# A change to a kernel

A Trainium2 kernel in raw Bass. Each change is traced through the code before it is run; then its result is given, and at the end why.

## The inputs

From the reference program:

~~~python
D_MODEL = 1024
BATCH = 1
SEQ = 512
DEPTH = 1
RET_HEADS = 4
RET_QK_DIM = 128
RET_V_DIM = 256
RET_CHUNK = 128
RET_QK_WIDTH = RET_HEADS * RET_QK_DIM
RET_V_WIDTH = RET_HEADS * RET_V_DIM
ROPE_BASE = 10000.0
SGU_GROUPS = 4
SGU_GROUP_DIM = 256
SGU_CHUNK = 128
SGU_WIDTH = SGU_GROUPS * SGU_GROUP_DIM
IN_WIDTHS = (RET_QK_WIDTH, RET_QK_WIDTH, RET_V_WIDTH, RET_V_WIDTH, SGU_WIDTH, SGU_WIDTH, D_MODEL, D_MODEL)
IN_WIDTH = 7168
IN_SPLITS = (512, 1024, 2048, 3072, 4096, 5120, 6144)
PEER_HEADS = 8
PEER_N_KEYS = 128
PEER_N_EXPERTS = PEER_N_KEYS * PEER_N_KEYS
PEER_KEY_DIM = 256
PEER_HALF = PEER_KEY_DIM // 2
PEER_TOPK = 16
PEER_TOKEN_BLOCK = 128
N_MOD = 6
EPS = 1e-6
_first_inputs = first_inputs
_narrow_inputs = first_inputs
DEPTH_2 = 2
CTX_LEN = 256
GRID_W = 64
BLOCK = 128
WINDOW = 128
NEG_INF = -1e30
H_A = 8
HKV_A = 2
G_A = H_A // HKV_A
HD_A = 64
SCALE_A = HD_A ** -0.5
H_B = 8
Q_LORA = 384
KV_LORA = 256
NOPE_B = 64
ROPE_B = 32
V_B = 64
W_C = 512
def setup_inputs(seed=0):
    out = dict(first_inputs(seed))
    for name, value in second_inputs(seed + 1).items():
        if name != "x":
            out[name + "_2"] = value
    return out
def setup_inputs(seed=0):
    import zlib
    import numpy as np
    out = dict(_drawn_inputs(seed))
    spreads = {}
    factors = {'c_2': 2.751,
     'ctx_2': 42.282,
     'c_ctx_2': 41.87,
     'b_mod_2': 8.0,
     'g_pre_2': 8.0,
     'g_post_2': 8.0,
     'sink_2': 8.0,
     'g_qa_2': 64.0,
     'w_qb_2': 37.139,
     'g_kva_2': 64.0,
     'w_kvb_2': 36.604,
     'conv_w_2': 2.753}
    for name, (base, spread) in spreads.items():
        noise = np.random.default_rng([zlib.crc32(name.encode()), seed]).standard_normal(out[name].shape)
        drawn = base * np.exp(spread * noise) if base else spread * noise
        out[name] = jnp.asarray(drawn.astype(out[name].dtype))
    for name, factor in factors.items():
        out[name] = (out[name] * factor).astype(out[name].dtype)
    return out
~~~

## The kernel

This version passes the check below. Parts that the changes do not touch are left out, as marked.

~~~python
import numpy as np
import concourse.bass as bass
from concourse import mybir
from contextlib import ExitStack
P = 128
D = 1024
T = 512
C = 256
A = T + C
KD = D // P
TX, TA = T // P, A // P
EPS = 1e-6
# ... lines 13 to 16 left out
LAYERS = 2
# ... lines 18 to 24 left out
RING = 8
QUAD, QUADS = 32, 4
SPREAD = (1, 2, 3, 0)
SLOTS = 4
# ... lines 29 to 35 left out
TB = 16
# ... lines 37 to 42 stand in the diff
AHEAD, STEP, WIDE = 11, 7, 7
# ... lines 44 to 74 left out
CONSTS = [("ident", 128), ("perm128", 128), ("permA", 128), ("iota128", 128)]
# ... lines 76 to 81 left out
        self.jobs, self.by_key, self.ranks = [], {}, {"A": 0, "V": 0}
        self.chunks, self.free, self.chunk_at = [], [], {}
        self.splits, self.split_at, self.split_of, self.limit, self.look = [], {}, {}, np.inf, LOOK
        self.summing, self.mods, self.in_bank = {}, [None] * MODS0, {}
    def chunk(self, key, what, split=True):
        n = len(self.chunks)
        self.chunk_at[key] = n
# ... lines 89 to 97 left out
    def job(self, key, owner, frees=(), bank=None):
        j = Job()
        j.key, j.owner, j.fill, j.rank = key, owner, len(self.jobs), self.ranks[owner]
        j.bank = j.fill % RING if bank is None else bank
        j.before = self.in_bank.get(j.bank)
# ... lines 103 to 106 left out
        assert key not in self.by_key
        self.by_key[key] = j
# ... lines 109 to 123 left out
def make_plan():
    p = Plan()
    def lin(key, what, owner, n, cols=("x",)):
        for f in range(n):
            p.chunk((key, f), (*what, f))
            for c in cols:
                p.job((key, f, c), owner, [(key, f)] if c == cols[-1] else [])
    def rows(key, what, owner, beside, means=False):
        for pair in range(4):
# ... lines 133 to 140 left out
    def spreads(key):
        for g in SPREAD:
            p.job((*key, "to", g), "V" if g in SPREAD[2:] else "A")
# ... lines 144 to 174 left out
    for name, at in (("g_ret", 2048), ("u", 3072)):
# ... lines 176 to 185 left out
    for gate, at, name in (("gate_a", 5120, "ret_out"), ("gate_b", 6144, "sgu_out")):
# ... lines 187 to 228 left out
    for l in range(LAYERS):
        upd = l < LAYERS - 1
# ... lines 231 to 238 left out
        p.job((("latkv", l), 0, "c"), "A")
# ... lines 240 to 247 stand in the diff
        p.job(("krb", l, "c"), "A")
        if l == 0:
            latents("lat", "qlb", 0)
# ... lines 251 to 256 stand in the diff
        p.limit += QL - 1 + l
# ... lines 258 to 382 left out
        for f in range(4):
            for name, owner in (("cc", "A"), ("uc", "V"), ("bc", "V"), ("zc", "A")):
# ... lines 385 to 390 stand in the diff
            for f in range(8):
                p.look = LOOK + (f >= 6)
                p.chunk((("wo", l), f), ("w_o", l, f))
# ... lines 394 to 396 left out
                if f == 1:
                    spreads(("post", l, "c"))
                if f == 3:
                    p.job(("pre", l + 1, "c"), "A")
# ... lines 401 to 410 stand in the diff
    return p
class Counts:
    def __init__(self, eng, plan):
        self.eng, self.plan = eng, plan
        self.made, self.taken, self.last = {}, {}, None
    def at(self, sem, value):
        assert value > 0
        return value
    def inc(self, sem):
        self.made[sem.name] = self.made.get(sem.name, 0) + 1
        self.last = sem
        return 1
    def own(self):
        return self.last, self.at(self.last, self.made[self.last.name])
    def next(self, sem, n=1):
        self.taken[sem.name] = self.taken.get(sem.name, 0) + n
        return self.at(sem, self.taken[sem.name])
    def filling(self, filled, key):
        return self.at(filled, self.plan.by_key[key].fill + 1)
    def reading(self, sem, key):
        return self.at(sem, self.plan.by_key[key].rank + 1)
    def loaded(self, w_loaded, n):
        return w_loaded[n % SLOTS], 16 * (n // SLOTS + 1)
    def emptied(self, filled, v_used, n):
        c = self.plan.splits[n - SLOTS]
        return (v_used, self.plan.summing[c]) if c in self.plan.summing else (filled, self.plan.free[c])
def build(nc, plan, d, out):
    f32, u32, i32 = mybir.dt.float32, mybir.dt.uint32, mybir.dt.int32
# ... lines 439 to 444 stand in the diff
    ctx = ExitStack()
    with ctx:
        def sb(name, shape, dt=f32):
            return ctx.enter_context(nc.sbuf_tensor(name, shape, dt))
        vec = sb("vec", [P, NVEC])
        consts = {n: sb(n, [P, w]) for n, w in CONSTS}
# ... lines 451 to 457 left out
        post = sb("post", [P, LAYERS, 2, KD])
        rt0 = -(-nc.sbuf_base // 32) * 32
        rt = sb("rt", [P, A])
        rk = sb("rk", [P, A])
        cond = nc.alloc_sbuf_tensor_at("cond", [P, D], f32, offset=rt0 + 4 * T)
        tab = sb("tab", [P, 4096])
# ... lines 464 to 471 left out
        def place(name, at, *dims, dt=f32):
            assert at + int(np.prod(dims)) <= POOL, name
            return nc.alloc_sbuf_tensor_at(name, [P, *dims], dt, offset=pool0 + 4 * at)
        WR = place("WR", 0, SLOTS, KD, P)
        WH, WL = place("WH", 4096, SLOTS, KD, P, dt=f32r), place("WL", 8192, SLOTS, KD, P, dt=f32r)
        X0 = 12288
        bank = [ctx.enter_context(nc.psum_tensor(f"bank{b}", [P, 512], f32)) for b in range(RING)]
        def sem(name):
            return ctx.enter_context(nc.semaphore(name))
        filled = sem("filled")
        act_read, dve_read = sem("act_read"), sem("dve_read")
        act_step, dve_step = sem("act_step"), sem("dve_step")
# ... lines 484 to 500 left out
        sgu_loaded, sub_loaded, out_done = sem("sgu_loaded"), sem("sub_loaded"), sem("out_done")
# ... lines 502 to 519 left out
        t_full, t_hi, t_split = sem("t_full"), sem("t_hi"), sem("t_split")
        x_kept, x_back = sem("x_kept"), sem("x_back")
        res_ready = sem("res_ready")
# ... lines 523 to 529 left out
        cr_ready, ch_high, ch_ready = sem("cr_ready"), sem("ch_high"), sem("ch_ready")
# ... lines 531 to 536 stand in the diff
        def col(t, tt):
            return t[:, tt * P:(tt + 1) * P]
# ... lines 539 to 589 left out
        H2 = {"x": (Hxh, Hxl), "c": (Hch, Hcl)}
        B0 = X0 + 12288
        X2 = place("X2", B0 + 14336, KD, A)
# ... lines 593 to 613 left out
        y2h, y2l = place("y2h", B0 + 3072, 4, A, dt=f32r), place("y2l", B0 + 6144, 4, A, dt=f32r)
        SG, SG2 = place("SG", B0 + 19200, 2, A), place("SG2", B0 + 6144, 2, A)
        C1, ZP = place("C1", B0 + 15360, 2, A), place("ZP", B0 + 16896, 2, A + 4)
# ... lines 617 to 622 stand in the diff
                for n_, t_ in (("A", SrowA), ("B", SrowB))}
# ... lines 624 to 632 left out
        def own_cols(c):
            return slice(0, T if c == "x" else C)
# ... lines 635 to 637 left out
        def _(sp):
# ... lines 639 to 704 left out
            for c in range(2, NK):
                load(v0 + c)
                if c == XT_FROM:
                    sp.wait_ge(filled, k.filling(filled, ("U", NK - 1)))
                    sp.wait_ge(xt_stored, 16)
                if 0 <= c - XT_FROM < 2 * KD and (c - XT_FROM) % 2 == 0:
                    j = (c - XT_FROM) // 2
                    sp.dma_start(X1[:, j, :], xt_dram[:, j, :]).then_inc(xt_back, 16)
# ... lines 713 to 715 left out
                if 2 <= t < NK // KPT and part < GATE_PARTS:
# ... lines 717 to 722 stand in the diff
            pool.wait_ge(sgu_loaded, 64)
            nc.gpsimd.affine_select(out=ws, in_=ws, pattern=[[0, 4], [1, P]], compare_op=ALU.is_ge,
                                           fill=0.0, base=0, channel_multiplier=-1).then_inc(ws_ready, k.inc(ws_ready))
# ... lines 726 to 758 left out
        def _(pe):
# ... lines 760 to 764 left out
            def halves(key):
                n = plan.split_at[key]
                pe.wait_ge(w_split, k.at(w_split, n + 1))
                return WH[:, n % SLOTS, :, :], WL[:, n % SLOTS, :, :]
            def three(a, b):
                return [(a[0], b[0]), (a[1], b[0]), (a[0], b[1])]
# ... lines 771 to 780 left out
                def calls(b):
                    for n, (a, r) in enumerate(pairs):
                        if tiles is not None and n % per == 0:
                            pe.wait_ge(tiles, k.next(tiles))
                        yield nc.tensor.matmul(b[0:rows, out_cols], a, r, start=n == 0, stop=n == len(pairs) - 1)
# ... lines 786 to 798 left out
            def linear(key, chunk, src, cols, rows=P, tiles=None):
                wh, wl = halves(chunk)
                pairs = []
                for j in range(KD):
                    pairs += three((wh[:, j, 0:rows], wl[:, j, 0:rows]), [h[:, j, cols] for h in src])
                product(key, slice(0, cols.stop - cols.start), pairs, rows, tiles, 3)
# ... lines 805 to 821 left out
            def two_chunks(parts, src, cols):
                banks = []
                for key, _ in parts:
                    before = plan.by_key[key].before
                    free = act_read if before.owner == "A" else dve_read
                    pe.wait_ge(free, k.reading(free, before.key))
                    banks.append(bank[plan.by_key[key].bank][:, 0:cols.stop - cols.start])
                for tiles in ((0, 1, 2), (3, 4, 5), (6, 7)):
                    for i, (_, chunk) in enumerate(parts):
                        wh, wl = halves(chunk)
                        for j in tiles:
                            if i == 0:
                                pe.wait_ge(t_split, k.next(t_split))
                            for n, (a, r) in enumerate(three((wh[:, j, :], wl[:, j, :]), [h[:, j, cols] for h in src])):
# ... lines 836 to 841 stand in the diff
            H1 = (Hh, Hl)
            def token_rows(key, means=None):
                for pair in range(4):
# ... lines 845 to 848 left out
                    s0 = plan.split_at[(key, 2 * pair)] % SLOTS
# ... lines 850 to 855 left out
            def sum_squares(key, src, n, w, ready=sq_ready):
                q = w // QUADS
                def calls(b):
# ... lines 859 to 865 left out
            def spread_norm(key, r_, w):
                pe.wait_ge(norm_ready, k.next(norm_ready))
                for g in SPREAD:
                    p0 = slice(QUAD * g, QUAD * (g + 1))
                    product((*key, "to", g), slice(0, w // QUADS), [(ones[p0, :], r_[p0, 0:w // QUADS])])
# ... lines 871 to 878 left out
                def calls(b):
                    for i in range(KD):
                        p0 = QUAD * (i % QUADS)
                        yield nc.tensor.matmul(b[p0:p0 + QUAD, 0:256], cvec[:, i, :], wvec[j][:, i, :],
                                               start=i < QUADS, stop=i >= KD - QUADS)
# ... lines 884 to 886 left out
                def calls(b):
                    for i in range(2):
                        yield nc.tensor.matmul(b[:, i:i + 1], mrow[:, j % 2, i * P:(i + 1) * P], V("fold"),
                                               start=True, stop=True)
# ... lines 891 to 912 left out
                    def calls(b, h=h, e=e):
                        for jt in range(TX):
                            yield nc.tensor.matmul(
                                b[:, jt * P:T], Vr[:, jt, h * RET_DV + e * P:h * RET_DV + (e + 1) * P],
                                ST[:, h % 2, jt, jt * P:T], start=jt == 0, stop=jt == TX - 1)
# ... lines 918 to 949 left out
                def calls(b, f=f):
                    for n in range(TX):
                        yield nc.tensor.matmul(col(b, n), SV[:, n, f * P:(f + 1) * P], ws[:, f // 2, :],
                                               start=True, stop=True)
# ... lines 954 to 976 left out
                        def calls(b, half=half):
                            for j in range(4):
                                yield nc.tensor.transpose(col(b, j), col(XW[:, 4 * half + j, :], SPARSE),
                                                          consts["ident"][:, :])
# ... lines 981 to 983 left out
                    def calls(b, f=f - 1):
                        for t in range(TX):
                            yield nc.tensor.matmul(col(b, t), col(Q2[:, f % 2, :], t), sub[:, f, :],
                                                   start=True, stop=True)
# ... lines 988 to 993 left out
                def calls(b):
                    for t in range(4):
                        yield nc.tensor.matmul(col(b, t), hotB[:, n % HOTS, t, :], hotA[:, n % HOTS, t, :],
                                               start=True, stop=True)
# ... lines 998 to 1000 left out
                def calls(b):
                    for n, src in enumerate((kk1, kk2, gg)):
                        yield nc.tensor.transpose(col(b, n), src.rearrange("p a b -> p (a b)"), consts["ident"][:, :])
# ... lines 1004 to 1027 left out
                nc.tensor.transpose(bank[sums[dd].bank][:, TN:T], acc[:, 0, dd * P:(dd + 1) * P], consts["ident"][:, :])\
                    .then_inc(filled, 1)
            def first_sums():
# ... lines 1031 to 1037 left out
                for n, j in enumerate(V_ORDER):
                    pe.wait_ge(sq_ready, k.next(sq_ready))
                    on = dict(start=n == 0, stop=n == KD - 1)
                    for g in range(QUADS):
                        last = nc.tensor.matmul(bp[QUAD * g:QUAD * (g + 1), 0:q], gw[:, j, :],
                                                X2W[:, j, g * q:(g + 1) * q], **on)
                    if n == KD - 1:
                        last.then_inc(filled, 1)
                    for g in range(QUADS):
                        last = nc.tensor.matmul(bf[QUAD * g:QUAD * (g + 1), 0:q], ones[:, 0:QUAD],
                                                X2W[:, j, g * q:(g + 1) * q], **on)
                    if n == KD - 1:
                        last.then_inc(filled, 1)
            for l in range(LAYERS):
                upd = l < LAYERS - 1
                xc = ("x", "c") if upd else ("x",)
                def latent(key, f, c):
                    linear(((key, l), f, c), ((key, l), f), H2[c], own_cols(c))
                def rotary_key(c):
# ... lines 1057 to 1066 stand in the diff
                if l == 0:
# ... lines 1068 to 1073 stand in the diff
                    for _ in values_c:
                        pass
                def queries_a():
                    for i in range(6):
# ... lines 1078 to 1082 left out
                        if i:
                            f = KEY_FIRST[i - 1]
                            pe.wait_ge(act_read, k.reading(act_read, ("qa", l, f, "x")))
# ... lines 1086 to 1092 left out
                        def calls(b, tiles=tiles, c=c):
                            for n, t in enumerate(tiles):
                                vt = col(vT[:, 0, :], t) if upd or c == "x" else col(vc, t - TX)
                                yield nc.tensor.transpose(col(b, n), vt, consts["ident"][:, :])
# ... lines 1097 to 1103 left out
                            def calls(b, t0=t0, t1=t1):
                                for t in range(t0, t1):
                                    yield nc.tensor.transpose(col(b, t - t0), col(Srow[kind][u % 4], t),
                                                              consts["ident"][:, :])
# ... lines 1108 to 1134 left out
                            pe.wait_ge(act_read, k.reading(act_read, ("T", "A", l, 2 * j + 1, 1 if len(tiles) > 4 else 0)
                                                           if j else ("vat", l, "c")))
                            def calls(b, j=j, tiles=tiles):
                                for n_, t in enumerate(tiles):
                                    for s in range(2):
                                        r_ = slice(HDA * s, HDA * (s + 1))
                                        yield nc.tensor.matmul(b[r_, 0:P], vA[:, t, r_], PTA[j % 2][:, s, n_, :],
                                                               start=n_ == 0, stop=n_ == len(tiles) - 1)
# ... lines 1143 to 1179 left out
                            pe.wait_ge(act_read, k.reading(act_read, ("T", "B", l, 2 * j + 1, 1 if len(tiles) > 4 else 0)))
# ... lines 1181 to 1196 left out
                            def calls(bk, c=c, f=f):
                                for n_, t in enumerate(range(0, TX) if c == "x" else range(TX, TA)):
                                    yield nc.tensor.transpose(col(bk, n_), col(spread_at(f), t),
                                                              consts["ident"][:, :])
# ... lines 1201 to 1247 left out
                for f in range(4):
# ... lines 1249 to 1254 stand in the diff
                    q = n_ // QUADS
                    def calls(b):
                        for n, (tile, ready) in enumerate(((OS[:, 0, xcols(c)], os_summed), (OS[:, KD - 1, xcols(c)], sq_ready))):
                            pe.wait_ge(ready, k.next(ready))
                            for g in range(QUADS):
                                yield nc.tensor.matmul(b[QUAD * g:QUAD * (g + 1), 0:q], ones[:, 0:QUAD],
                                                       tile[:, g * q:(g + 1) * q], start=n == 0, stop=n == 1)
                    fill(("post", l, c), calls)
                if upd:
                    two_chunks([((("woc", l), f, "c"), (("woc", l), f)) for f in range(2)], H2["c"], own_cols("c"))
# ... lines 1265 to 1275 stand in the diff
                        spread_norm(("post", l, "c"), rt[:, T:A], C)
                    if upd and f == 3:
# ... lines 1278 to 1290 stand in the diff
        def _(act):
            k = Counts(act, plan)
            dma = act.dma_start
            dma(vec[:, :], d["vec"][:, :]).then_inc(vec_loaded, 16)
            def high(n):
                c = plan.splits[n]
                act.wait_ge(*k.loaded(w_loaded, c))
                if n >= SLOTS:
                    act.wait_ge(*k.emptied(filled, v_used, n))
# ... lines 1300 to 1311 left out
            def filled_at(key):
                ahead(key)
                return k.filling(filled, key)
# ... lines 1315 to 1317 left out
            def out_of(key, dst, src_cols, func=ACT.Copy, rows=P, **kw):
                act.wait_ge(filled, filled_at(key))
                j = plan.by_key[key]
                assert j.owner == "A" and k.made.get(act_read.name, 0) == j.rank, key
                src = src_cols(bank[j.bank]) if callable(src_cols) else bank[j.bank][0:rows, src_cols]
                act.activation(dst, src, func, **kw).then_inc(act_read, k.inc(act_read))
# ... lines 1324 to 1327 left out
            def root(key, r_, w, n):
                out_of(key, r_[:, 0:w // QUADS], slice(0, w // QUADS), ACT.Sqrt,
                       scale=QUAD * QUAD / n, bias=epsq[:, 0:1])
            def spread_norm(key, r_, w):
                q = w // QUADS
                for g in SPREAD[:2]:
                    out_of((*key, "to", g), r_[:, g * q:(g + 1) * q], slice(0, q))
# ... lines 1335 to 1511 left out
            for c in range(NK):
# ... lines 1513 to 1520 left out
                if c == 24:
# ... lines 1522 to 1526 left out
                    dma(X2[:, 4:KD, T:A], d["ctx"][:, 4:KD, :]).then_inc(ctx_loaded, 16)
# ... lines 1528 to 1531 left out
            dma(tab[:, 0:4 * T + 3 * P], d["tab2"][:, :]).then_inc(tab2_loaded, 16)
            act.wait_ge(filled, k.filling(filled, ("V", KD - 1)))
            dma(X2[:, 0:4, T:A], d["ctx"][:, 0:4, :]).then_inc(rest_loaded, 16)
# ... lines 1535 to 1537 left out
            for l in range(LAYERS):
                upd = l < LAYERS - 1
                xc = ("x", "c") if upd else ("x",)
# ... lines 1541 to 1546 stand in the diff
                           scale=QUAD * QUAD / D, bias=epsx[:, 0:1])
                    root(("final",), rk, T, D)
                    latent("latkv", 1, "c")
                else:
                    for j in range(KD):
                        act.wait_ge(res_ready, k.next(res_ready))
                        square(X2, X2W, j, T)
                        if j == 1:
# ... lines 1555 to 1566 stand in the diff
                        out_of(("va", l, "c"), vc, slice(0, C))
# ... lines 1568 to 1576 left out
                def rows_out(kind, us, j):
                    if j >= 2:
                        act.wait_ge(filled, filled_at(("Y", kind, l, j - 2)))
                    for s in range(2):
                        u = 2 * j + s
                        tiles = us[u][3] - us[u][2] + 2
# ... lines 1583 to 1711 left out
                for f in range(5):
                    if f < 4:
# ... lines 1714 to 1717 left out
                        for c in xc:
                            out_of(("zc", l, f, c), C2[:, f % 2, xcols(c)], slice(0, T if c == "x" else C), ACT.Silu)
# ... lines 1720 to 1725 stand in the diff
                for f in range(8):
# ... lines 1727 to 1733 left out
                def projected(key, f, c, last):
                    n_ = T if c == "x" else C
                    act.wait_ge(filled, filled_at(key))
                    act.activation(OS[:, f, xcols(c)], bank[plan.by_key[key].bank][:, 0:n_], ACT.Square)\
                        .then_inc(sq_ready if last else os_ready, k.inc(sq_ready if last else os_ready))
                    out_of(key, OF[:, f, xcols(c)], slice(0, n_), ACT.Identity,
                           scale=post[:, l, 0 if c == "x" else 1, f:f + 1])
                if upd:
                    for f in range(8):
                        projected((("woc", l), f, "c"), f, "c", f == KD - 1)
                        if f == 0:
# ... lines 1745 to 1755 stand in the diff
                        spread_norm(("post", l, "c"), rt[:, T:A], C)
                    if upd and f == 2:
                        for j in BACK_ORDER:
                            act.wait_ge(resc_ready, k.next(resc_ready))
                            act.activation(X2W[:, j, T:A], X2[:, j, T:A], ACT.Square).then_inc(sq_ready, k.inc(sq_ready))
                    if upd and f == 3:
                        root(("pre", l + 1, "c"), rt[:, T:A], C, D)
                    if upd and f == 4:
                        spread_norm(("pre", l + 1, "c"), rt[:, T:A], C)
# ... lines 1765 to 1778 stand in the diff
            v = nc.vector
            v1 = v.scalar_tensor_tensor
            def low(n):
                dve.wait_ge(w_hi, k.at(w_hi, n + 1))
                if n >= SLOTS:
                    dve.wait_ge(*k.emptied(filled, v_used, n))
# ... lines 1785 to 1826 left out
            def bank_of(key):
                ahead(key)
                dve.wait_ge(filled, k.filling(filled, key))
                j = plan.by_key[key]
                assert j.owner == "V" and k.made.get(dve_read.name, 0) == j.rank, key
                return bank[j.bank]
# ... lines 1833 to 1850 left out
            def inverted(key, r_, w):
                dve.wait_ge(act_read, act_at(key))
                v.reciprocal(r_[:, 0:w // QUADS], r_[:, 0:w // QUADS]).then_inc(norm_ready, k.inc(norm_ready))
            def spread_norm(key, r_, w):
                q = w // QUADS
                for g in SPREAD[2:]:
                    v.tensor_copy(r_[:, g * q:(g + 1) * q], bank_of((*key, "to", g))[:, 0:q])\
                        .then_inc(dve_read, k.inc(dve_read))
                dve.wait_ge(*k.own())
                dve.wait_ge(act_read, act_at((*key, "to", SPREAD[1])))
# ... lines 1861 to 2286 left out
            for l in range(LAYERS):
# ... lines 2288 to 2332 left out
                            v.tensor_tensor_reduce(Srow["A"][u % 4][:, at:at + n_], b[:, 0:n_], add, -HDA ** -0.5, bound,
                                                   ALU.add, ALU.min,
                                                   least[:, qb, h:h + 1] if part else firsts[:, u % 8:u % 8 + 1])\
# ... lines 2336 to 2431 left out
                def branch(b):
# ... lines 2433 to 2435 left out
                    for f in range(4):
                        dve.wait_ge(act_read, act_at((("z", b, l), f, xc[-1])))
# ... lines 2438 to 2440 left out
                        for c in xc:
                            n_ = T if c == "x" else C
                            v.tensor_tensor(yT[:, f, xcols(c)], bank_of(("yt", b, l, f, c))[:, 0:n_],
                                            yT[:, f, xcols(c)], ALU.mult).then_inc(dve_read, k.inc(dve_read))
# ... lines 2445 to 2450 stand in the diff
                v.tensor_tensor(QH[NOPE:QKB, 0, 0:T], b[QKB:P, :], sinB[QKB:P, :], ALU.mult)\
# ... lines 2452 to 2460 left out
                inverted(("qn", l), rt, w)
                spread_norm(("qn", l), rt, w)
# ... lines 2463 to 2469 stand in the diff
                attend_a()
                branch(0)
                for f in range(4):
# ... lines 2473 to 2477 left out
                    for c, z0, n_ in spans:
                        dve.wait_ge(act_read, act_at(("cc", l, f, c)))
# ... lines 2480 to 2518 left out
                def residual(f, c, done):
                    v.tensor_tensor(OF[:, f, xcols(c)], OF[:, f, xcols(c)], rt[:, xcols(c)], ALU.mult)\
                        .then_inc(dve_step, k.inc(dve_step))
                    dve.wait_ge(*k.own())
                    v.tensor_tensor(X2[:, f, xcols(c)], X2[:, f, xcols(c)], OF[:, f, xcols(c)], ALU.add)\
                        .then_inc(done, k.inc(done))
                added = {}
                if upd:
# ... lines 2527 to 2533 stand in the diff
                    if upd and f == 1:
                        spread_norm(("post", l, "c"), rt[:, T:A], C)
                        dve.wait_ge(x_back, k.at(x_back, 16 * (l + 1)))
                    if upd and f in (1, 2):
                        for j in BACK_ORDER[4 * (f - 1):4 * f]:
                            if j == 0:
                                dve.wait_ge(first_back, 16)
# ... lines 2541 to 2546 left out
                            scaled_c(l + 1, j)
# ... lines 2548 to 2561 stand in the diff
def lay_chunk(what, a):
    kind, rest = what[0], what[1:]
# ... lines 2564 to 2568 left out
    if kind in ("w_in", "w_ret_out", "w_sgu_out", "w_out", "peer_w_q"):
        at = rest[0] + rest[1] * P
        return tiles_of(a[kind][0][:, at:at + P])
    if kind == "in2":
        at = rest[1] + (rest[2] * P if len(rest) > 2 else 0)
# ... lines 2574 to 2613 left out
def swap(n, half, at=0):
# ... lines 2615 to 2622 left out
    consts = np.concatenate([np.eye(P, dtype=f), swap(P, 64), swap(P, 32),
                             np.tile(np.arange(P, dtype=f), (P, 1))], axis=1)
# ... lines 2625 to 2647 left out
def kernel(**inputs):
# ... lines 2649 to 2651 left out
    plan = make_plan()
# ... lines 2653 to 2665 left out
    consts, tab1, tab2 = shape_constants()
# ... lines 2667 to 2679 left out
    nc = bacc.Bacc("TRN2", target_bir_lowering=False, num_devices=1)
# ... lines 2681 to 2688 stand in the diff
~~~

## The check

Each version is built for the chip and then run in the instruction-level simulator with its race detector on. The run must end, and the outputs must be finite and agree with the reference within bounds. A version can fail by a data race, a semaphore race, a deadlock, NaN or inf, wrong values, a read of memory that it has not written, or a refusal by the build. The simulator fills memory that was never written with NaN and refuses most reads of bytes that still belong to an earlier tile.

## Change 1, to the kernel above

~~~diff
--- before.py
+++ after.py
@@ -37,6 +37,7 @@
 NTB = TN // TB
 KPT, GES = 8, 8
 GATE_PARTS = 6
+LATE_ROWS = ((0, 1), (2, 3, 4), (5, 6, 7))
 TSPLIT = 24
 ROWS = 4
 PICKS = PH * PK
@@ -240,8 +241,12 @@
         if l == 0:
             p.job(("pre", l, "x"), "A")
             p.job(("final",), "A")
+        for j in LATE_ROWS[0] if l else ():
+            p.job(("xrow", j), "A")
         latents("latkv", "kvlb", 1)
         p.job((("latkv", l), 1, "c"), "A")
+        for j in LATE_ROWS[1] if l else ():
+            p.job(("xrow", j), "A")
         if l == 0:
             spreads(("pre", l, "x"))
         p.chunk(("krb", l), ("krb", l))
@@ -251,6 +256,8 @@
             p.job((("lat", l), 0, "c"), "A")
         else:
             p.job(("pre", l, "x"), "A")
+            for j in LATE_ROWS[2]:
+                p.job(("xrow", j), "A")
             spreads(("pre", l, "x"))
             p.chunk(("vac", l), ("in2", l, IN_AT["va"]))
             p.job(("va", l, "c"), "A", [("vac", l)])
@@ -385,6 +392,9 @@
                 p.chunk((name, l, f), ("in2", l, IN_AT[name], f))
                 for c in xc:
                     p.job((name, l, f, c), owner, [(name, l, f)] if c == xc[-1] else [])
+        if not upd:
+            for half in range(2):
+                p.job(("postrow", half), "A")
         merge(2)
         if upd:
             lin(("woc", l), ("w_o", l), "A", 8, ("c",))
@@ -401,10 +411,14 @@
                 if f == 4:
                     spreads(("pre", l + 1, "c"))
             p.look = LOOK
+            p.job(("post", l, "x"), "A")
+            spreads(("post", l, "x"))
         else:
-            lin(("wo", l), ("w_o", l), "A", 8)
-        p.job(("post", l, "x"), "A")
-        spreads(("post", l, "x"))
+            for pair in range(4):
+                for s in range(2):
+                    p.chunk((("wo", l), 2 * pair + s), ("w_o", l, 2 * pair + s))
+                for t in range(TX):
+                    p.job((("wo", l), pair, t), "V", [(("wo", l), 2 * pair + s) for s in range(2)] if t == TX - 1 else [])
     assert len(p.mods) == MODS
     p.mod_of = {c: n for n, c in enumerate(p.mods) if n >= MODS0}
     p.row_of = {n: i for i, n in enumerate(n for n, what in enumerate(p.chunks) if what[0] != "V")}
@@ -439,6 +453,7 @@
     ALU, ACT, AX = mybir.AluOpType, mybir.ActivationFunctionType, mybir.AxisListType.X
     f32r = mybir.dt.float32r
     x_dram = nc.dram_tensor("x_kept", [P, KD, A], f32, kind="Internal").ap()
+    rows_dram = nc.dram_tensor("rows_kept", [P, TX, D], f32, kind="Internal").ap()
     gates_dram = nc.dram_tensor("gates_by_expert", [NK // KPT, P, NTB, KPT * TB], f32, kind="Internal").ap()
     ge_dram = nc.dram_tensor("gelu_by_expert", [NK, P, TN], f32, kind="Internal").ap()
     xt_dram = nc.dram_tensor("x_between", [P, KD, T], f32, kind="Internal").ap()
@@ -531,6 +546,8 @@
         resc_ready, gated_c, first_back = sem("resc_ready"), sem("gated_c"), sem("first_back")
         sink_in, sink_ready = sem("sink_in"), sem("sink_ready")
         os_ready, os_summed = sem("os_ready"), sem("os_summed")
+        part_squared, mean_ready, root_ready = sem("part_squared"), sem("mean_ready"), sem("root_ready")
+        out_ready = sem("out_ready")
         block = ctx.enter_context(nc.Block())
         def V(name, k=0, n=1):
             return vec[:, VEC[name] + k:VEC[name] + k + n]
@@ -617,6 +634,12 @@
         C2 = tab[:, 2560:4096].rearrange("p (a b) -> p a b", a=2)
         OF = place("OF", B0, KD, A)
         OS = place("OS", B0 + 6144, KD, A)
+        XR = place("XR", B0 + 10240, TX, D)
+        OR, squared = place("OR", B0, TX, D), place("squared", B0 + 4096, 4, TX, 256)
+        sumq, mean3 = place("sumq", B0 + 8192, 4, TX), place("mean3", B0 + 8208, TX)
+        rootq = place("rootq", B0 + 8216, TX)
+        XB = place("XB", B0 + 15360, TX, D)
+        post_row = tab[:, 0:D]
         cosA, sinA, cosB, sinB = (tab[:, k * T:(k + 1) * T] for k in range(4))
         band = tab[:, 4 * T:4 * T + 3 * P]
         Srow = {n_: [t_[:, r, :] for r in range(3)] + [tab[:, 2560:2560 + A]]
@@ -717,6 +740,15 @@
                     load_gates(t, part * NTB // GATE_PARTS, (part + 1) * NTB // GATE_PARTS)
             for n in range(v0 + NK, len(plan.chunks)):
                 load(n)
+                if n == plan.chunk_at[("vac", 1)] + SLOTS:
+                    sp.wait_ge(act_read, k.reading(act_read, ("xrow", KD - 1)))
+                    sp.dma_start(rows_dram[:, :, :], XR[:, :, :]).then_inc(x_kept, 16)
+            for t in range(TX):
+                for half in range(2):
+                    sp.wait_ge(out_ready, 2 * t + half + 1)
+                    cols = slice(half * D // 2, (half + 1) * D // 2)
+                    sp.dma_start(out[:, t, cols], XB[:, t, cols]).then_inc(out_done, 16)
+            sp.wait_ge(out_done, 16 * 2 * TX)
         @block.gpsimd
         def _(pool):
             k = Counts(pool, plan)
@@ -836,6 +868,28 @@
                                 last = nc.tensor.matmul(banks[i], a, r, start=j == 0 and n == 0, stop=j == KD - 1 and n == 2)
                         if tiles[-1] == KD - 1:
                             last.then_inc(filled, 1)
+            def out_rows(l):
+                for pair in range(4):
+                    for s in range(2):
+                        halves((("wo", l), 2 * pair + s))
+                    s0 = plan.split_at[(("wo", l), 2 * pair)] % SLOTS
+                    assert s0 % 2 == 0
+                    groups = ((0, 1, 2), (3, 4, 5), (6, 7)) if pair == 0 else (range(KD),)
+                    for tiles in groups:
+                        for t in range(TX):
+                            job = plan.by_key[(("wo", l), pair, t)]
+                            if tiles[0] == 0:
+                                free = act_read if job.before.owner == "A" else dve_read
+                                pe.wait_ge(free, k.reading(free, job.before.key))
+                            b = bank[job.bank][:, 0:256]
+                            for j in tiles:
+                                if pair == 0 and t == 0:
+                                    pe.wait_ge(t_split, k.next(t_split))
+                                for n, (a, r) in enumerate(three([col(h[:, j, :], t) for h in H2["x"]],
+                                                                 [w[:, s0:s0 + 2, j, :] for w in (WH, WL)])):
+                                    last = nc.tensor.matmul(b, a, r, start=j == 0 and n == 0, stop=j == KD - 1 and n == 2)
+                            if tiles[-1] == KD - 1:
+                                last.then_inc(filled, 1)
             def together(parts, src):
                 for _ in by_tile(parts, src):
                     pass
@@ -1057,10 +1111,21 @@
                     linear(("krb", l, c), ("krb", l), H2[c], own_cols(c), P if c == "x" else QKB)
                 if l == 0:
                     pe.wait_ge(ch_ready, k.next(ch_ready, KD))
+                def rows_kept(tiles):
+                    for j in tiles:
+                        pe.wait_ge(res_ready, k.at(res_ready, KD + j + 1))
+                        def calls(b, j=j):
+                            for t in range(TX):
+                                yield nc.tensor.transpose(col(b, t), col(X2[:, j, 0:T], t), consts["ident"][:, :])
+                        fill(("xrow", j), calls)
                 latent("latkv", 0, "c")
                 if l == 0:
                     first_sums()
+                else:
+                    rows_kept(LATE_ROWS[0])
                 latent("latkv", 1, "c")
+                if l:
+                    rows_kept(LATE_ROWS[1])
                 if l == 0:
                     spread_norm(("pre", l, "x"), rt, T)
                 rotary_key("c")
@@ -1068,6 +1133,7 @@
                     latent("lat", 0, "c")
                 else:
                     sum_squares(("pre", l, "x"), lambda j: X2W[:, j, 0:T], KD, T)
+                    rows_kept(LATE_ROWS[2])
                     values_c = in_halves(("va", l, "c"), ("vac", l), H2["c"], own_cols("c"))
                     next(values_c)
                     spread_norm(("pre", l, "x"), rt, T)
@@ -1249,6 +1315,14 @@
                     for name in ("cc", "uc", "bc", "zc"):
                         for c in xc:
                             linear((name, l, f, c), (name, l, f), H2[c], own_cols(c))
+                if not upd:
+                    for half in range(2):
+                        def calls(b, half=half):
+                            for n in range(4):
+                                j = 4 * half + n
+                                yield nc.tensor.transpose(col(b, n), post[:, l, 0, j:j + 1].to_broadcast([P, P]),
+                                                          consts["ident"][:, :])
+                        fill(("postrow", half), calls)
                 merge(2)
                 def post_sums(c):
                     n_ = T if c == "x" else C
@@ -1265,11 +1339,10 @@
                     for f in range(2, 8):
                         linear((("woc", l), f, "c"), (("woc", l), f), H2["c"], own_cols("c"))
                 else:
-                    two_chunks([((("wo", l), f, "x"), (("wo", l), f)) for f in range(2)], H2["x"], own_cols("x"))
-                for f in range(8):
-                    if upd or f > 1:
-                        linear((("wo", l), f, "x"), (("wo", l), f), H2["x"], own_cols("x"),
-                               tiles=t_split if f == 0 else None)
+                    out_rows(l)
+                for f in range(8) if upd else ():
+                    linear((("wo", l), f, "x"), (("wo", l), f), H2["x"], own_cols("x"),
+                           tiles=t_split if f == 0 else None)
                     if upd and f == 0:
                         post_sums("c")
                     if upd and f == 1:
@@ -1278,13 +1351,12 @@
                         sum_squares(("pre", l + 1, "c"), lambda j: X2W[:, BACK_ORDER[j], T:A], KD, C)
                     if upd and f == 4:
                         spread_norm(("pre", l + 1, "c"), rt[:, T:A], C)
-                post_sums("x")
                 if upd:
+                    post_sums("x")
                     pe.wait_ge(ch_ready, k.next(ch_ready, KD))
                     keys_c = in_halves(("qa", l + 1, 4, "c"), ("kac", l + 1), H2["c"], own_cols("c"))
                     next(keys_c)
-                spread_norm(("post", l, "x"), rt, T)
-                if upd:
+                    spread_norm(("post", l, "x"), rt, T)
                     for _ in keys_c:
                         pass
         @block.scalar
@@ -1541,6 +1613,9 @@
                 w = A if upd else T
                 def latent(key, f, c):
                     out_of(((key, l), f, c), LAT[:, f + (QL if key == "latkv" else 0), xcols(c)], own_cols(c))
+                def rows_kept(tiles):
+                    for j in tiles:
+                        out_of(("xrow", j), XR[:, :, j * P:(j + 1) * P], lambda b: b[:, :].rearrange("p (t n) -> p t n", t=TX))
                 if l == 0:
                     latent("latkv", 0, "c")
                     out_of(("pre", l, "x"), rt[:, 0:T // QUADS], slice(0, T // QUADS), ACT.Sqrt,
@@ -1555,12 +1630,16 @@
                             out_of(("qa", l, 4, "c"), kc, slice(0, C))
                         if j == 3:
                             latent("latkv", 0, "c")
+                        if j == 4:
+                            rows_kept(LATE_ROWS[0])
                         if j == 5:
                             latent("latkv", 1, "c")
+                        if j == 6:
+                            rows_kept(LATE_ROWS[1])
                         if j == 7:
                             out_of(("krb", l, "c"), KR[0:QKB, 0, T:A], slice(0, C), rows=QKB)
-                    dma(x_dram[:, :, :], X2[:, :, :]).then_inc(x_kept, 16)
                     root(("pre", l, "x"), rt, T, D)
+                    rows_kept(LATE_ROWS[2])
                 spread_norm(("pre", l, "x"), rt, T)
                 for j in range(KD):
                     if l and j == 2:
@@ -1720,6 +1799,9 @@
                     if f:
                         act.wait_ge(c_ready, k.at(c_ready, 4 * l + f))
                         high_tile(y2h[:, f - 1, 0:w], yT[:, f - 1, 0:w])
+                if not upd:
+                    for half in range(2):
+                        out_of(("postrow", half), post_row[:, half * 512:(half + 1) * 512], slice(0, 512))
                 merge(2)
                 sqrt_table(3 + l)
                 act.wait_ge(filled, filled_at(("gate", 2, l, 7, xc[-1])))
@@ -1745,11 +1827,25 @@
                             dma(X2[:, 2:KD, :], x_dram[:, 2:KD, :]).then_inc(x_back, 16)
                         act.wait_ge(gated, k.next(gated))
                         high_tile(Hxh[:, f, :], M4[:, f, 0:T])
-                for f in range(8):
+                for pair in range(4) if not upd else ():
+                    for t in range(TX):
+                        key = (("wo", l), pair, t)
+                        act.wait_ge(filled, filled_at(key))
+                        act.activation(squared[:, pair, t, :], bank[plan.by_key[key].bank][:, 0:256], ACT.Square,
+                                       accum_out=sumq[:, pair, t:t + 1]).then_inc(part_squared, k.inc(part_squared))
+                        if pair == t == 0:
+                            dma(XB[:, :, :], rows_dram[:, :, :]).then_inc(x_back, 16)
+                        if pair == 3:
+                            last_sum = k.own()
+                            if t == 0:
+                                act.wait_ge(mean_ready, 1)
+                            act.wait_ge(*last_sum)
+                            act.activation(rootq[:, t:t + 1], sumq[:, pair, t:t + 1], ACT.Sqrt, scale=1.0 / D,
+                                           bias=mean3[:, t:t + 1]).then_inc(root_ready, k.inc(root_ready))
+                for f in range(8) if upd else ():
                     projected((("wo", l), f, "x"), f, "x", f == KD - 1)
                     if f == 0:
-                        first = 0 if not upd else 2
-                        dma(X2[:, 0:first or KD, :], x_dram[:, 0:first or KD, :]).then_inc(first_back if upd else x_back, 16)
+                        dma(X2[:, 0:2, :], x_dram[:, 0:2, :]).then_inc(first_back, 16)
                     if upd and f == 0:
                         root(("post", l, "c"), rt[:, T:A], C, D)
                     if upd and f == 1:
@@ -1765,14 +1861,10 @@
                     if upd and f in (5, 6):
                         for j in range(4 * (f - 5), 4 * (f - 4)):
                             shift_c(l + 1, j)
-                root(("post", l, "x"), rt, T, D)
                 if upd:
+                    root(("post", l, "x"), rt, T, D)
                     through(("krb", l + 1))
-                spread_norm(("post", l, "x"), rt, T)
-            for f in range(0, KD, 2):
-                act.wait_ge(res_ready, k.next(res_ready, 2))
-                dma(out[:, f:f + 2, :], X2[:, f:f + 2, 0:T]).then_inc(out_done, 16)
-            act.wait_ge(out_done, 16 * KD // 2)
+                    spread_norm(("post", l, "x"), rt, T)
         @block.vector
         def _(dve):
             k = Counts(dve, plan)
@@ -2445,6 +2537,8 @@
                     for f in range(4):
                         low_tile(y2l[:, f, 0:w], yT[:, f, 0:w], y2h[:, f, 0:w])
                     merge(b)
+                if l:
+                    dve.wait_ge(x_kept, k.at(x_kept, 16 * (l + 1)))
                 b = bank_of(("krb", l, "x"))
                 v.tensor_tensor(KR[NOPE:QKB, 0, 0:T], b[NOPE:QKB, :], cosB[NOPE:QKB, :], ALU.mult)\
                     .then_inc(dve_step, k.inc(dve_step))
@@ -2463,7 +2557,8 @@
                 for j in range(QL):
                     v1(LAT[:, j, 0:w], LAT[:, j, 0:w], V(f"qa{l}", j), rt[:, 0:w], ALU.mult, ALU.mult)\
                         .then_inc(lat_ready, k.inc(lat_ready))
-                dve.wait_ge(x_kept, k.at(x_kept, 16 * (l + 1)))
+                if l == 0:
+                    dve.wait_ge(x_kept, k.at(x_kept, 16))
                 attend_b()
                 branch(1)
                 queries_a()
@@ -2527,7 +2622,34 @@
                     for f in range(8):
                         squares_added((("woc", l), f, "c"), f, "c")
                         sum_low("x", f)
-                for f in range(8):
+                for pair in range(4) if not upd else ():
+                    for t in range(TX):
+                        b = bank_of((("wo", l), pair, t))
+                        if pair < 3:
+                            dve.wait_ge(part_squared, k.next(part_squared))
+                        cols = slice(pair * 256, (pair + 1) * 256)
+                        v.tensor_tensor(OR[:, t, cols], b[:, 0:256], post_row[:, cols], ALU.mult)\
+                            .then_inc(dve_read, k.inc(dve_read))
+                        if pair == 3:
+                            scaled_row = k.own()
+                            dve.wait_ge(root_ready, k.next(root_ready))
+                            v.reciprocal(rootq[:, t:t + 1], rootq[:, t:t + 1]).then_inc(dve_step, k.inc(dve_step))
+                            dve.wait_ge(*k.own())
+                            dve.wait_ge(*scaled_row)
+                            if t == 0:
+                                dve.wait_ge(x_back, k.at(x_back, 16 * (l + 1)))
+                            for half in range(2):
+                                cols = slice(half * D // 2, (half + 1) * D // 2)
+                                v1(XB[:, t, cols], OR[:, t, cols], rootq[:, t:t + 1], XB[:, t, cols], ALU.mult, ALU.add)\
+                                    .then_inc(out_ready, k.inc(out_ready))
+                    if pair in (1, 2):
+                        a, b = (sumq[:, 0, :], sumq[:, 1, :]) if pair == 1 else (mean3[:, :], sumq[:, 2, :])
+                        v.tensor_tensor(mean3[:, :], a, b, ALU.add).then_inc(dve_step, k.inc(dve_step))
+                        dve.wait_ge(*k.own())
+                    if pair == 2:
+                        v.tensor_scalar(mean3[:, :], mean3[:, :], 1.0 / D, EPS, ALU.mult, ALU.add)\
+                            .then_inc(mean_ready, k.inc(mean_ready))
+                for f in range(8) if upd else ():
                     squares_added((("wo", l), f, "x"), f, "x")
                     if upd and f == 0:
                         inverted(("post", l, "c"), rt[:, T:A], C)
@@ -2548,14 +2670,14 @@
                     if upd and f in (5, 6):
                         for j in range(4 * (f - 5), 4 * (f - 4)):
                             lowered_c(l + 1, j)
-                inverted(("post", l, "x"), rt, T)
                 if upd:
+                    inverted(("post", l, "x"), rt, T)
                     through(("krb", l + 1))
-                spread_norm(("post", l, "x"), rt, T)
-                dve.wait_ge(x_back, k.at(x_back, 16 * (l + 1)))
-                for f in range(8):
-                    residual(f, "x", res_ready)
-                dve.wait_ge(*k.own())
+                    spread_norm(("post", l, "x"), rt, T)
+                    dve.wait_ge(x_back, k.at(x_back, 16 * (l + 1)))
+                    for f in range(8):
+                        residual(f, "x", res_ready)
+                    dve.wait_ge(*k.own())
 def tiles_of(w):
     k, n = w.shape
     return w.reshape(k // P, P, n).transpose(1, 0, 2).reshape(P, k // P * n)
@@ -2681,8 +2803,8 @@
     f32 = mybir.dt.float32
     arrays = {n: np.ascontiguousarray(v) for n, v in arrays.items()}
     d = {n: nc.dram_tensor(f"in_{n}", v.shape, f32, kind="ExternalInput").ap() for n, v in arrays.items()}
-    out = nc.dram_tensor("out_features", (P, KD, T), f32, kind="ExternalOutput").ap()
+    out = nc.dram_tensor("out_features", (P, TX, D), f32, kind="ExternalOutput").ap()
     build(nc, plan, d, out)
     got = run_bass_kernel_spmd(nc, [{f"in_{n}": v for n, v in arrays.items()}], core_ids=[0])
     y = got.results[0]["out_features"]
-    return np.ascontiguousarray(y.transpose(2, 1, 0).reshape(1, T, D))
+    return np.ascontiguousarray(y.transpose(1, 0, 2).reshape(1, T, D))
~~~

### Trace

1. The diff, in order.
   - `LATE_ROWS` splits eight new jobs `xrow` 2/3/3; two `postrow` jobs are added. Layer 1's `wo` becomes 16 V-owned jobs, and its `post` and spread jobs go.
   - `rows_dram` [P,4,1024] is added, with semaphores `part_squared`, `mean_ready`, `root_ready`, `out_ready`.
   - Aliases: XR, OR, squared, sumq, mean3, rootq, XB, and `post_row` in `tab`.
   - SP stores XR, and at the end stores XB halves to `out`.
   - PE gains `out_rows`, `rows_kept` and the postrow transposes.
   - ACT evacuates rows, squares `wo` banks with `accum_out`, and takes roots.
   - DVE's `x_kept` wait moves. DVE scales banks by `post_row`, sums squares and adds the residual.
   - `out` becomes (P, TX, D), and the host transpose follows.

2. Job order in layer 1. The plan has latkv 0 c, xrow 0-1, latkv 1 c, xrow 2-4, krb c, pre x, xrow 5-7, spreads, va c. ACT evacuates at j==3 latkv 0, j==4 rows 0-1, j==5 latkv 1, j==6 rows 2-4, j==7 krb c, then root, rows 5-7 and `spread_norm`. PE fills in the same order. `next(values_c)` only starts va's bank before the spreads. Ranks and fills agree.

3. Is `pe.wait_ge(res_ready, k.at(res_ready, KD + j + 1))` reachable? It asks for 9 to 16. Layer 0's x residual gives eight increments; another eight must come from the first block, whose lines are left out. No failure can be shown. ACT has passed residual tile 4 when it asks for rows 0-1, and tile 6 when it asks for rows 2-4, so no cycle appears there.

4. XR layout and the transpose. XR is B0+10240 to B0+14336, exactly where X2 begins. It overlaps layer 0's OS (B0+6144 to B0+12288), whose last reader is the `post_sums("x")` matmul; the later residual depends on that result, and rows follow the residual. A transpose of `col(X2[:, j, 0:T], t)` gives token rows, and `"p (t n) -> p t n"` lands them in XR's columns j·128 to j·128+127. Shapes match at [128,4,128].

5. Can SP and DVE wait on each other through `x_kept`? SP first executes `load(n)` with n = vac+4, then waits for xrow 7. That load reuses vac's WR slot, so it needs vac split. PE needs vac split at `next(values_c)`, before the pre spreads that DVE must read ahead of krb x. DVE has therefore lowered vac before its moved wait. SP's store then needs only ACT's rows. No cycle is visible. Layer 0's 16 on `x_kept` is awaited by DVE before SP's later store can add 16, so 32 is unambiguous.

6. Round trip of the rows. ACT issues the load of XB from `rows_dram` only after `filled` for (wo,0,0). That fill follows the `t_split` waits, whose increments follow DVE's `x_kept` 32. DRAM write before read is ordered. XB is B0+15360 to B0+19456, inside the X2 range that the removed DMA also overwrote at this point. DVE waits `x_back` 32 before its first XB read.

7. Other aliases. OR ends at B0+4096 and squared at B0+8192; sumq takes 16 words, mean3 4 words at 8208, and rootq 4 at 8216. None overlap one another. y2h and y2l end at B0+9216; their merge matmuls precede `wo` on PE, where matmuls complete in order. ACT writes `post_row` after waiting `c_ready`, and DVE reads it after `part_squared` 1. The broadcast transpose puts `post[k]` in every row, so feature j·128+k meets its own factor.

8. PE `out_rows`. Pair 0 uses three tile groups over four banks, and takes `t_split` only at t==0: eight waits before the last group ends. Each output is 256 fp32 columns, 1 KiB, in one bank. Start is only at j==0, n==0, and stop at j==7, n==2. Pair 1 takes the other four banks. Pair 2 reuses pair 0's banks after `dve_read`, pair 3 reuses pair 1's. The slot parity is asserted, and the omitted plan lines decide it.

9. Statistics. DVE takes `part_squared` 1-4 in pair 0, 5-8 in pair 1, 9-12 in pair 2. After pair 1 mean3 is sumq0+sumq1; after pair 2 it adds sumq2, waits, and scales by 1/D plus EPS. ACT waits `mean_ready` 1 and its own accumulate before `Sqrt` with scale 1/D and bias mean3. The root is that of the full mean plus EPS. DVE waits `root_ready`, inverts rootq, waits, and uses it. The arithmetic is right.

10. Who reads each `wo` bank, and in what order? ACT runs `act.activation(squared[...], bank[...][:, 0:256], ACT.Square, ...)` after `filled`. DVE runs `v.tensor_tensor(OR[:, t, cols], b[:, 0:256], ...)`. Between them stands:
    `if pair < 3: dve.wait_ge(part_squared, k.next(part_squared))`.
    For pair 0, t=0, DVE waits 1, so the square is complete. For pair 2, t=3, it waits 12. This also makes `dve_read` a sound release for PE, covering ACT's read.

11. Pair 3, t=0: `bank_of` waits only `filled`, and ACT waits only the same `filled` value. No `part_squared` 13 is taken. `root_ready` is awaited after DVE's bank read has been issued, and ACT never waits `dve_read` there. The two reads of the same bank, all four quadrants, are unordered, and both become ready at one increment. The same holds for t=1, 2 and 3.

12. Does read against read close it? The bytes are not modified, and no later fill reuses these banks, so a pure byte race would not arise. The Trainium skill's PSUM page, however, counts two engines on one bank and quadrant as `PSUM_COLLISION` even when both only read, ScalarE with VectorE included, and says colliding readers mostly get wrong data. The wait present for pairs 0-2 is exactly what is missing. The suspicion stands.

13. Output. `out_ready` rises twice per t to 8, and SP waits 2t+half+1, each half after its `v1`. Eight stores give 128, which equals `16 * 2 * TX`. `y.transpose(1, 0, 2)` orders tokens as t·128+p. This closes.

14. Weighing: order, counts, values and the final layout hold on the printed lines; `res_ready` and some aliases rest on omitted lines. The one demonstrated fault is in pair 3 of layer 1, where ScalarE and VectorE read one PSUM bank with no order on any schedule. A checker that treats such a pair as a bank conflict stops there; one that compares only writes with reads would let it through. The forecast is a PSUM bank conflict, with real doubt about read-read detection.

Verdict before the run: it fails with a data race (chance of passing: 43 in 100).

### Result

The version failed with a data race.

~~~text
PsumBankConflict: PSUM bank conflict (core 0): Activation READ(bank0) and the earlier DVE READ(bank0) both use PSUM bank 0, partitions 0-31, and nothing orders them: the earlier instruction is DVE instruction #3475 and engine Activation is only synchronized with DVE instructions through #3468.
Prior Instruction I-37148 : DVE TensorTensor wait:S[filled]>=1505 out=[dt.float32@OR_162_set+768:[[4096, 128], [1, 256]]] in=[dt.float32@bank0_set:[[512, 128], [1, 256]], dt.float32@tab_set+768:[[4096, 128], [1, 256]]] op=AluOpType.mult  update:S[dve_read]++1
Current Instruction I-30054 : ACT Activation wait:S[filled]>=1505 out=[dt.float32@squared_163_set+3072:[[4096, 128], [1, 256]], dt.float32@sumq_164_set+12:[[16, 128], [1, 1]]] in=[dt.float32@bank0_set:[[512, 128], [1, 256]], 0, 1, 0] func=ActivationFunctionType.Square  update:S[part_squared]++1
~~~

## Trying a fix

Step 11 found this fault. `OR+768` and `sumq+12` are pair 3, t=0; both bank 0 reads wait only `filled` 1505, and ACT is synchronized with DVE through #3468, short of #3475. The repair extends the `part_squared` wait to pair 3, at all four t.

~~~diff
--- before.py
+++ after.py
@@ -2626,6 +2626,5 @@
                     for t in range(TX):
                         b = bank_of((("wo", l), pair, t))
-                        if pair < 3:
-                            dve.wait_ge(part_squared, k.next(part_squared))
+                        dve.wait_ge(part_squared, k.next(part_squared))
                         cols = slice(pair * 256, (pair + 1) * 256)
                         v.tensor_tensor(OR[:, t, cols], b[:, 0:256], post_row[:, cols], ALU.mult)\
~~~

DVE now waits `part_squared` 13 to 16 before its four pair 3 reads, so each follows ACT's square of that bank. ACT's squares need nothing from those reads: `mean_ready` is raised after pair 2, and ACT never waits `root_ready`. Counts close at 16 and no cycle arises. What remains is the tail behind the stop, the root, the residual and the output stores, where a hidden fault could still show; the printed waits look complete. Chance of passing: 88 in 100.

The patched version passed the check.

The pass confirms that `part_squared` 13 to 16 close the conflict and that nothing behind the stop fails the check; the patched version was not run on a chip. The patch cures the fault: the square and the multiply now have an order on every trip. It gives up only the overlap of those two bank reads in pair 3 and keeps the whole change.

## Why change 1 failed

The rule is that nothing may leave two engines unordered on one PSUM bank and quadrant, reads against reads included. It comes from the message and the Trainium skill's PSUM page. By that page, overlapping ScalarE and VectorE reads raise `PSUM_COLLISION` on a chip and mostly return wrong data (not run for this kernel). Before the change, `projected` made both printed reads of each `wo` bank on ACT.

The trace in hindsight. The forecast was right. Steps 10 to 12 decided it, and the message settles the doubt in step 14 about read against read, since the checker does report it. Step 11's extension to t=1, 2 and 3 follows from the code but is not named by the message. Steps 3, 5 and 8 rested partly on left-out lines: the first eight `res_ready` increments, the DVE order before `krb`, and the slot parity. The patched version's pass meets the checker on those points but does not settle the chip.

To carry over. When a change gives a PSUM bank a second reader on another engine, check every trip, especially one exempted by a condition, for a wait, direct or through a chain of waits, that orders the two reads. ScalarE and VectorE reads of one bank and quadrant need an order even though neither writes.
